# A change to a kernel

A Trainium2 kernel in Tile for eight cores. Each change is traced through the code before it is run; then its result is given, and at the end why.

## The reference

~~~python
import jax, jax.numpy as jnp
from jax import lax
import numpy as np
D_MODEL = 2048
BATCH = 1
SEQ = 256
DEPTH = 2
GRID_W = 64
MLA_HEADS = 8
Q_LORA = 512
KV_LORA = 512
QK_NOPE = 128
QK_ROPE = 64
V_HEAD = 128
ROPE_THETA = 10000.0
Q_BLOCK = 128
NA_HEADS = 8
NA_HEAD_DIM = 128
NA_KH = 8
NA_KW = 16
D_FF = 4 * D_MODEL
EPS = 1e-6
MLA_W = MLA_HEADS * V_HEAD
NA_W = NA_HEADS * NA_HEAD_DIM
IN_WIDTHS = (Q_LORA, KV_LORA, QK_ROPE, NA_W, NA_W, NA_W, D_MODEL, D_MODEL)
IN_SPLITS = tuple(int(v) for v in np.cumsum(IN_WIDTHS)[:-1])
IN_TOTAL = int(sum(IN_WIDTHS))
kernel_name = "hybrid_mla_natten_sqrelu_encoder"
def rmsnorm(x, g):
    xf = x.astype(jnp.float32)
    y = xf * lax.rsqrt(jnp.mean(xf * xf, axis=-1, keepdims=True) + EPS)
    return (y * g.astype(jnp.float32)).astype(x.dtype)
def rope(x, cos, sin):
    x1, x2 = jnp.split(x, 2, axis=-1)
    return jnp.concatenate([x1 * cos - x2 * sin, x2 * cos + x1 * sin], axis=-1)
def mla_attention(q_nope, q_pe, k_nope, k_pe, v):
    B, S, H, _ = q_nope.shape
    nblk = S // Q_BLOCK
    scale = (QK_NOPE + QK_ROPE) ** -0.5
    qn_b = q_nope.reshape(B, nblk, Q_BLOCK, H, QK_NOPE).transpose(1, 0, 2, 3, 4)
    qp_b = q_pe.reshape(B, nblk, Q_BLOCK, H, QK_ROPE).transpose(1, 0, 2, 3, 4)
    def block(args):
        qn, qp = args
        s = (jnp.einsum('bqhd,bkhd->bhqk', qn, k_nope)
             + jnp.einsum('bqhd,bkd->bhqk', qp, k_pe)).astype(jnp.float32) * scale
        p = jax.nn.softmax(s, axis=-1).astype(v.dtype)
        return jnp.einsum('bhqk,bkhd->bqhd', p, v)
    out = lax.map(block, (qn_b, qp_b))
    return out.transpose(1, 0, 2, 3, 4).reshape(B, S, H * V_HEAD)
def neighbourhood_attention(q, k, v, rpb):
    B, S, H, d = q.shape
    rows = S // GRID_W
    kh = min(NA_KH, rows)
    r = jnp.arange(rows)
    row_start = jnp.clip(r - kh // 2, 0, rows - kh)
    row_idx = row_start[:, None] + jnp.arange(kh)[None, :]
    c = jnp.arange(GRID_W)
    col_start = jnp.clip(c - NA_KW // 2, 0, GRID_W - NA_KW)
    col_ok = (c[None, :] >= col_start[:, None]) & (c[None, :] < col_start[:, None] + NA_KW)
    qg = q.reshape(B, rows, GRID_W, H, d)
    kg = k.reshape(B, rows, GRID_W, H, d)[:, row_idx]
    vg = v.reshape(B, rows, GRID_W, H, d)[:, row_idx]
    s = jnp.einsum('brqhd,brikhd->brhqik', qg, kg).astype(jnp.float32) * (d ** -0.5)
    dy = row_idx - r[:, None] + (NA_KH - 1)
    dx = jnp.clip(c[None, :] - c[:, None], -(NA_KW - 1), NA_KW - 1) + (NA_KW - 1)
    bias = rpb.astype(jnp.float32)[:, dy][..., dx]
    bias = bias.transpose(1, 0, 3, 2, 4)
    s = jnp.where(col_ok[:, None, :], s + bias[None], -jnp.inf)
    p = jax.nn.softmax(s.reshape(B, rows, H, GRID_W, kh * GRID_W), axis=-1)
    p = p.reshape(B, rows, H, GRID_W, kh, GRID_W).astype(v.dtype)
    out = jnp.einsum('brhqik,brikhd->brqhd', p, vg)
    return out.reshape(B, S, H * d)
def setup_float32(seed: int = 0) -> dict:
    key = jax.random.key(0)
    ks = jax.random.split(key, 16)
    f32 = jnp.float32
    def w(k, shape, fan_in):
        return jax.random.normal(k, shape, f32) * fan_in ** -0.5
    def gain(k, shape):
        return 1.0 + 0.01 * jax.random.normal(k, shape, f32)
    return {
        "x": jax.random.normal(ks[0], (BATCH, SEQ, D_MODEL), f32),
        "norm_mix": gain(ks[1], (DEPTH, D_MODEL)),
        "w_in": w(ks[2], (DEPTH, D_MODEL, IN_TOTAL), D_MODEL),
        "norm_qa": gain(ks[3], (DEPTH, Q_LORA)),
        "w_uq": w(ks[4], (DEPTH, Q_LORA, MLA_HEADS * (QK_NOPE + QK_ROPE)), Q_LORA),
        "norm_kva": gain(ks[5], (DEPTH, KV_LORA)),
        "w_ukv": w(ks[6], (DEPTH, KV_LORA, MLA_HEADS * (QK_NOPE + V_HEAD)), KV_LORA),
        "rpb": 0.02 * jax.random.normal(ks[7], (DEPTH, NA_HEADS, 2 * NA_KH - 1, 2 * NA_KW - 1), f32),
        "w_o_mla": w(ks[8], (DEPTH, MLA_W, D_MODEL), MLA_W),
        "w_o_na": w(ks[9], (DEPTH, NA_W, D_MODEL), NA_W),
        "w_out": w(ks[10], (DEPTH, D_MODEL, D_MODEL), D_MODEL),
        "norm_mlp": gain(ks[11], (DEPTH, D_MODEL)),
        "w_ff1": w(ks[12], (DEPTH, D_MODEL, D_FF), D_MODEL),
        "w_ff2": w(ks[13], (DEPTH, D_FF, D_MODEL), D_FF),
        "norm_final": gain(ks[14], (D_MODEL,)),
    }
def reference_float32(x, norm_mix, w_in, norm_qa, w_uq, norm_kva, w_ukv, rpb, w_o_mla, w_o_na,
              w_out, norm_mlp, w_ff1, w_ff2, norm_final):
    B, S, _ = x.shape
    pos = jnp.arange(S, dtype=jnp.float32)
    inv_freq = 1.0 / (ROPE_THETA ** (jnp.arange(0, QK_ROPE, 2, dtype=jnp.float32) / QK_ROPE))
    ang = pos[:, None] * inv_freq[None, :]
    cos = jnp.cos(ang).astype(x.dtype)
    sin = jnp.sin(ang).astype(x.dtype)
    for l in range(DEPTH):
        u = rmsnorm(x, norm_mix[l])
        proj = u @ w_in[l]
        c_q, c_kv, k_pe, q_na, k_na, v_na, gate_a, gate_b = jnp.split(proj, IN_SPLITS, axis=-1)
        q = (rmsnorm(c_q, norm_qa[l]) @ w_uq[l]).reshape(B, S, MLA_HEADS, QK_NOPE + QK_ROPE)
        kv = (rmsnorm(c_kv, norm_kva[l]) @ w_ukv[l]).reshape(B, S, MLA_HEADS, QK_NOPE + V_HEAD)
        q_nope, q_pe = q[..., :QK_NOPE], q[..., QK_NOPE:]
        k_nope, v = kv[..., :QK_NOPE], kv[..., QK_NOPE:]
        q_pe = rope(q_pe, cos[:, None, :], sin[:, None, :])
        k_pe = rope(k_pe, cos, sin)
        y_a = mla_attention(q_nope, q_pe, k_nope, k_pe, v) @ w_o_mla[l]
        hs = (B, S, NA_HEADS, NA_HEAD_DIM)
        y_b = neighbourhood_attention(q_na.reshape(hs), k_na.reshape(hs), v_na.reshape(hs), rpb[l]) @ w_o_na[l]
        merged = jax.nn.sigmoid(gate_a) * y_a + jax.nn.sigmoid(gate_b) * y_b
        x = x + merged @ w_out[l]
        h = rmsnorm(x, norm_mlp[l]) @ w_ff1[l]
        x = x + jnp.square(jax.nn.relu(h)) @ w_ff2[l]
    return rmsnorm(x, norm_final)
_drawn_inputs = setup_float32
def setup_float32(seed=0):
    import zlib
    import numpy as np
    out = dict(_drawn_inputs(seed))
    spreads = {}
    factors = {'norm_mix': 8.0,
     'norm_qa': 8.0,
     'norm_kva': 8.0,
     'rpb': 8.0,
     'norm_mlp': 4.886,
     'norm_final': 5.589}
    for name, (base, spread) in spreads.items():
        noise = np.random.default_rng([zlib.crc32(name.encode()), seed]).standard_normal(out[name].shape)
        drawn = base * np.exp(spread * noise) if base else spread * noise
        out[name] = __import__('jax').numpy.asarray(drawn.astype(out[name].dtype))
    for name, factor in factors.items():
        out[name] = (out[name] * factor).astype(out[name].dtype)
    return out
def setup_inputs():
    return {k: jnp.asarray(v).astype(jnp.bfloat16) for k, v in setup_float32(0).items()}
def reference(**inputs):
    out = reference_float32(**{k: v.astype(jnp.float32) for k, v in inputs.items()})
    return jax.tree.map(lambda v: v.astype(jnp.bfloat16), out)
~~~

## The kernel

This version passes the check below. Parts that the changes do not touch are left out, as marked.

~~~python
import numpy as np
import concourse.bass as bass
from concourse import mybir
BF = mybir.dt.bfloat16
HF = mybir.dt.float16
FP = mybir.dt.float32
ALU = mybir.AluOpType
AF = mybir.ActivationFunctionType
AX = mybir.AxisListType
SYNC = (mybir.DependencyClass.Sync, mybir.DependencyReason.SCHED_ONLY)
ALL = ("core_a", "core_b", "hbm")
GROUPS = [list(range(8))]
EPS = 1e-6
D = 2048
S = 256
DEPTH = 2
CHAIN = 3
def input_shard_spec():
    return {
        "w_uq": (None, None, ALL),
        "w_ukv": (None, None, ALL),
        "rpb": (None, ALL, None, None),
        "w_o_mla": (None, None, ALL),
# ... lines 24 to 30 stand in the diff
    inv = (1.0 / (10000.0 ** (np.arange(0, 64, 2, dtype=np.float32) / 64))).astype(np.float32)
    ang = (pos[:, None] * inv[None, :]).astype(np.float32)
    cos, sin = np.cos(ang), np.sin(ang)
    tq = np.concatenate([cos, cos, -sin, sin], axis=1).T
    nat = np.concatenate([cos, sin], axis=1).reshape(2, 128, 64).transpose(1, 0, 2)
# ... lines 36 to 41 left out
    jj = np.zeros((128, 128))
# ... lines 43 to 46 left out
def kernel(tc, ins, outs):
    nc = tc.nc
    out = outs[0]
    with (
        tc.sbuf_pool(name="const", bufs=1) as cst,
        tc.sbuf_pool(name="wts", bufs=1) as wp,
        tc.sbuf_pool(name="act", bufs=1) as ap,
        tc.sbuf_pool(name="tmp", bufs=1) as tp,
# ... lines 55 to 62 stand in the diff
    def sml(shape=(128, 512), dt=FP):
# ... lines 64 to 69 stand in the diff
    vpid = nc.vector.partition_id()
    xn = ap.tile([128, 2, D], BF, name="xn", tag="me")
    xin = ins["x"].rearrange("b (t p) d -> p (b t) d", p=128)
    for t in range(2):
        nc.sync.dma_start(out=xn[:, t], in_=xin[:, t])
# ... lines 75 to 86 stand in the diff
    idf = ctab[:, 448:576]
# ... lines 88 to 99 stand in the diff
        i = nc.sync.dma_start(out=dst, in_=src)
        if len(chain) >= CHAIN:
            tc.add_manual_dep(i.ins, chain[-CHAIN].ins.name, mybir.DependencyInfo(*SYNC), reason="weight stream")
        chain.append(i)
    wcols = {"c": (0, 128), "q": (1088, 128), "k": (2112, 128), "v": (3136, 128), "ga": (4160, 256), "gb": (6208, 256)}
    def load_in(l, names):
# ... lines 106 to 151 stand in the diff
    nc.sync.dma_start(out=xown[:], in_=xin[:, :, bass.ds(pid * 256, 256)])
    load_in(0, ["k", "v"])
    load_up(0)
    load_in(0, ["ga", "gb"])
    load_o(0)
# ... lines 157 to 166 stand in the diff
    def rsqrt_mean(dst, src, n, fac=None):
# ... lines 168 to 174 stand in the diff
        p = sml()
        mm(p[:, 0:128], onesf[:], dg[:], start=True, stop=True)
        nc.scalar.copy(out=dst, in_=p[:, 0:128])
    def sumsq_T(src, n, dst):
        sq = tmp([128, 256], FP, "sq", bufs=2)
        nc.scalar.activation(out=sq[:, 0:n * 128], in_=src, func=AF.Square)
        def fin():
            p = sml()
            for i in range(n):
                mm(p[:, 0:1], sq[:, i * 128:(i + 1) * 128], onesf[:, 0:1], start=(i == 0), stop=(i == n - 1))
            nc.vector.tensor_copy(out=dst, in_=p[:, 0:1])
        return fin
    def send(cc, dst, src, sem):
        inc = cc.remote_dma_broadcast_einops(dst, src, remote_sem=cc.sems[sem], repeat="R p f -> S p R f")
        cc.wait_inc(cc.sems[sem], inc, acquire=[dst])
    def total(dst, src):
        nc.vector.tensor_reduce(out=dst, in_=src.rearrange("p r o -> p (o r)"), axis=AX.X, op=ALU.add)
# ... lines 192 to 219 stand in the diff
        nc.vector.tensor_copy(out=own[:, 4 + 2 * l:6 + 2 * l], in_=gain[:, bass.ds(vpid * 2 + (32 + 16 * l), 2)])
        nc.vector.tensor_copy(out=own[:, 8 + l:9 + l], in_=gain[:, bass.ds(vpid + (64 + 8 * l), 1)])
    nc.vector.tensor_copy(out=jb[:], in_=ctab[:, 576:704])
    nc.gpsimd.dma_start(out=ctab[:, 0:448], in_=tabs[:, 0:448])
    v30 = tmp([30, 127], BF, "v30")
    nc.gpsimd.memset(v30[:], 0.0)
    nc.gpsimd.dma_start(out=v30[:, 48:79], in_=ins["rpb"].rearrange("l h a b -> (l h a) b"))
    skew = nc.dram_tensor("rpb_pad", [30 * 127], BF)
    nc.gpsimd.dma_start(out=skew[:].rearrange("(q f) -> q f", q=30), in_=v30[:])
    bias = cst.tile([128, DEPTH, 2, 4, 64], BF, name="bias")
    for l in range(DEPTH):
        for qy in range(4):
# ... lines 232 to 238 stand in the diff
        for c in range(2):
            nc.tensor.transpose(p[:, t, c], xown[:, t, c * 128:(c + 1) * 128], idb[:])
    nc.vector.tensor_copy(out=xT[:], in_=p[:])
    nc.vector.tensor_tensor(
# ... lines 243 to 254 stand in the diff
        last = l == DEPTH - 1
        def proj(p, wt, o, h):
            u = uk(h)
            for k in range(16):
                mm(p, wt[:, k, o:o + 128], u[:, k], start=(k == 0), stop=(k == 15))
# ... lines 260 to 266 stand in the diff
            ce, c2e, oen, oem = mix_tiles()
            block = tc.collective(replica_groups=GROUPS, shared_outs=[ce[:], c2e[:], oen[:], oem[:]], sems=7)
            cc = block.__enter__()
        def lat(h, cc):
# ... lines 271 to 284 stand in the diff
            proj(ps[:, 0:128], w[nm], 0, h)
            if rb[h] is None:
                nc.scalar.mul(d[:, h], ps[:, 0:128], sc)
            else:
                nc.vector.scalar_tensor_tensor(out=d[:, h], in0=ps[:, 0:128], scalar=sc, in1=rb[h], op0=ALU.mult, op1=ALU.mult)
        def na_v(h):
# ... lines 291 to 309 stand in the diff
                                    in1=r2[:, 0:32].unsqueeze(1).broadcast_to([128, 2, 32]), op=ALU.add)
            return kd
        def k_rope_T(kd, h):
            p = sml((128, 1024), HF)
            nc.tensor.transpose(p[:, 0:128], kd[:].rearrange("p a b -> p (a b)"), idh[:])
            nc.scalar.copy(out=kpe[:, h], in_=p[:, 0:128])
        def gate(g, h, c):
            ps = acc()
            proj(ps[:, 0:128], w["ga" if g == 0 else "gb"], c * 128, h)
            src = ps[:, 0:128]
            if rb[h] is not None:
                gr = tmp([128, 128], FP, "gr", bufs=2)
                nc.vector.tensor_tensor(out=gr[:], in0=src, in1=rb[h], op=ALU.mult)
                src = gr[:]
            nc.scalar.activation(out=th[g][h][:, c], in_=src, func=AF.Tanh, scale=0.5)
        def soft(s, scale, nm, t):
            st = tmp([128, 4], FP, f"st{nm}{t}")
            P = tmp([128, 256], HF, f"P{t}")
            nc.vector.reduce_max(out=st[:, 0:1], in_=s, axis=AX.X)
            if scale is None:
                sc = 1.0
                nc.vector.tensor_scalar(out=st[:, 1:2], in0=st[:, 0:1], scalar1=-1.0, scalar2=None, op0=ALU.mult)
            else:
                sc = scale
# ... lines 334 to 353 left out
        if l == 0:
            f0 = lat(0, cc)
            f1 = lat(1, cc)
            na_qk("q", 0)
            f0()
            na_qk("q", 1)
            f1()
            na_qk("k", 0)
# ... lines 362 to 378 stand in the diff
        for t in H:
            p = acc()
            mm(p[:, 0:256], jb[:], bias[:, l, t].rearrange("p y x -> p (y x)"), start=True, stop=False)
# ... lines 382 to 389 stand in the diff
        vm = tmp([128, 2, 128], HF, "vm")
        scq, pks, skd = [], [], []
        for h in H:
            pk, pq = acc(), sml()
            for j in range(4):
                mm(pq[:, 0:128], uq[:, j, 0:128], ce[:, h, j], start=(j == 0), stop=(j == 3))
            for j in range(4):
                mm(pq[:, 128:256], uq[:, j, 128:256], ce[:, h, j], start=(j == 0), stop=(j == 3))
            for j in range(4):
                mm(pk[:, 0:128], ukv[:, j, 0:128], ce[:, h, 4 + j], start=(j == 0), stop=(j == 3))
            for j in range(4):
                mm(pk[:, 128:256], ce[:, h, 4 + j], ukv[:, j, 128:256], start=(j == 0), stop=(j == 3))
            nc.scalar.copy(out=qnT[:, h], in_=pq[:, 0:128])
# ... lines 403 to 409 stand in the diff
                rsqrt_mean(sn[:], sn[:], 512, rbv[h])
                nc.vector.tensor_scalar(out=sn[:], in0=sn[:], scalar1=rbn[h], scalar2=None, op0=ALU.mult)
            skd.append(bcast_dg(sn[:, 1:2]))
            sq_ = tmp([128, 1], FP, f"scq{h}")
# ... lines 414 to 423 stand in the diff
            nc.vector.tensor_tensor(out=knT[:, h], in0=pks[h][:, 0:128], in1=skb[:], op=ALU.mult)
        op_ = tmp([128, 2, 2, 128], HF, "op")
        PT = [tp_(Pn[t], t) for t in H]
        for t in H:
            pv(PT[t], vn, op_[:, 0, t])
        send(cc, oen[:], op_[:, 0].rearrange("p a b -> p (a b)"), 4)
        pS = []
        for t in H:
            p = acc()
            mm(p[:, 0:256], qpT[:, t], kpe[:].rearrange("p a b -> p (a b)"), start=True, stop=False)
            mm(p[:, 0:256], qnT[:, t], knT[:].rearrange("p a b -> p (a b)"), start=False, stop=True)
            pS.append(p)
# ... lines 436 to 453 stand in the diff
            for c in range(2):
                for j in range(8):
                    mm(ps[:, c * 128:(c + 1) * 128], w["w_o_na"][:, j, c * 128:(c + 1) * 128], oen[:, j, h * 128:(h + 1) * 128],
                       start=(j == 0), stop=(j == 7))
            nc.vector.scalar_tensor_tensor(out=t2[:], in0=th[1][h][:], scalar=1.0, in1=ps[:, 0:256].rearrange("p (c t) -> p c t", c=2),
                                           op0=ALU.add, op1=ALU.mult)
            return t2
        def y_mla(h, t2, cc):
            ps = acc()
# ... lines 463 to 468 left out
            nc.vector.scalar_tensor_tensor(out=t1[:], in0=th[0][h][:], scalar=1.0, in1=ps[:, 0:256].rearrange("p (c t) -> p c t", c=2),
                                           op0=ALU.add, op1=ALU.mult)
            nc.vector.tensor_tensor(out=mg[:], in0=t1[:], in1=t2[:], op=ALU.add)
            send(cc, me[:, h].rearrange("p r c t -> p r (c t)"), mg[:].rearrange("p c t -> p (c t)"), h)
        def w_out(h, cc):
            ps = acc()
            for c in range(2):
                for r in range(8):
# ... lines 477 to 488 stand in the diff
                fin()
                send(cc, se[:, h], sx[:], 4 + h)
            return done
        def ff1(h, cc, hooks):
            for jj in range(4):
                for f in hooks.get(jj, ()):
                    f()
                ps = acc()
                for j2 in range(2):
                    for r in range(8):
# ... lines 499 to 538 stand in the diff
                    for c in range(2):
                        nc.tensor.transpose(p[:, c * 128:(c + 1) * 128], xT[:, t, c], idf)
                    nc.vector.tensor_copy(out=xnat[:, t], in_=p[:, 0:256])
# ... lines 542 to 622 stand in the diff
                    sf = tmp([128, 1], FP, f"sf{t}")
                    sq = tmp([128, 256], FP, "sq", bufs=2)
                    nc.scalar.activation(out=sq[:], in_=xnat[:, t], func=AF.Square, accum_out=sf[:])
# ... lines 626 to 637 stand in the diff
~~~

## The check

Each version is built for the chip and then run in the instruction-level simulator with its race detector on. The run must end, and the outputs must be finite and agree with the reference within bounds. A version can fail by a data race, a semaphore race, a deadlock, NaN or inf, wrong values, a read of memory that it has not written, or a refusal by the build. The simulator fills memory that was never written with NaN and refuses most reads of bytes that still belong to an earlier tile. Tile gives a tile its slot at its first write; tiles of one tag take their slots in the order in which the code first writes them, while other ready work may be reordered; a deadlock over slots is found when the kernel is built.

## Change 1, to the kernel above

~~~diff
--- before.py
+++ after.py
@@ -24,7 +24,7 @@
         "w_o_na": (None, None, ALL),
         "w_out": (None, None, ALL),
         "w_ff1": (None, None, ALL),
-        "w_ff2": (None, None, ALL),
+        "w_ff2": (None, ALL, None),
     }
 def _tables():
     pos = np.arange(S, dtype=np.float32)
@@ -55,8 +55,7 @@
         tc.psum_pool(name="acc", bufs=5) as pa,
         tc.psum_pool(name="sml", bufs=3) as pb,
     ):
-        with tc.manual_schedule(engines={mybir.EngineType.PE}):
-            _body(nc, tc, ins, out, cst, wp, ap, tp, pa, pb)
+        _body(nc, tc, ins, out, cst, wp, ap, tp, pa, pb)
 def _body(nc, tc, ins, out, cst, wp, ap, tp, pa, pb):
     def acc(shape=(128, 512), dt=FP):
         return pa.tile(list(shape), dt, name="acc", tag="acc")
@@ -64,6 +63,9 @@
         return pb.tile(list(shape), dt, name="sml", tag="sml")
     def tmp(shape, dt, name, bufs=1):
         return tp.tile(list(shape), dt, name=name, tag=name, bufs=bufs)
+    E = mybir.EngineType
+    region = tc.manual_schedule(engines={E.PE, E.DVE, E.Activation})
+    region.__enter__()
     mm = nc.tensor.matmul
     pid = nc.sync.partition_id()
     gpid = nc.gpsimd.partition_id()
@@ -75,12 +77,13 @@
     tabs = nc.inline_tensor(_tables(), name="tabs")
     ctab = cst.tile([128, 704], FP, name="ctab")
     nc.scalar.dma_start(out=ctab[:, 448:704], in_=tabs[:, 448:704])
-    grow = cst.tile([80, 128], BF, name="grow")
-    nc.scalar.dma_start(out=grow[0:32], in_=ins["norm_mix"].rearrange("l (k p) -> (l k) p", p=128))
-    nc.gpsimd.dma_start(out=grow[32:64], in_=ins["norm_mlp"].rearrange("l (k p) -> (l k) p", p=128))
+    growa = cst.tile([32, 128], BF, name="growa")
+    growb = cst.tile([48, 128], BF, name="growb")
+    nc.scalar.dma_start(out=growa[:], in_=ins["norm_mix"].rearrange("l (k p) -> (l k) p", p=128))
+    nc.gpsimd.dma_start(out=growb[0:32], in_=ins["norm_mlp"].rearrange("l (k p) -> (l k) p", p=128))
     for l in range(DEPTH):
-        nc.gpsimd.dma_start(out=grow[64 + 8 * l:68 + 8 * l], in_=ins["norm_qa"][l, :].rearrange("(k p) -> k p", p=128))
-        nc.gpsimd.dma_start(out=grow[68 + 8 * l:72 + 8 * l], in_=ins["norm_kva"][l, :].rearrange("(k p) -> k p", p=128))
+        nc.gpsimd.dma_start(out=growb[32 + 8 * l:36 + 8 * l], in_=ins["norm_qa"][l, :].rearrange("(k p) -> k p", p=128))
+        nc.gpsimd.dma_start(out=growb[36 + 8 * l:40 + 8 * l], in_=ins["norm_kva"][l, :].rearrange("(k p) -> k p", p=128))
     tq = ctab[:, 0:256]
     rnat = ctab[:, 256:384].rearrange("p (t f) -> p t f", t=2)
     maskt = ctab[:, 384:448]
@@ -88,12 +91,12 @@
     idh = cst.tile([128, 128], HF, name="idh")
     idb = cst.tile([128, 128], BF, name="idb")
     jb = cst.tile([128, 128], BF, name="jb")
-    nc.vector.tensor_copy(out=idh[:], in_=idf)
-    nc.vector.tensor_copy(out=idb[:], in_=idf)
     onesf = cst.tile([128, 128], FP, name="onesf")
     nc.vector.memset(onesf[:], 1.0)
     mh = cst.tile([128, 4], FP, name="mh")
     nc.vector.memset(mh[:], -0.5)
+    nc.vector.tensor_copy(out=idh[:], in_=idf)
+    nc.vector.tensor_copy(out=idb[:], in_=idf)
     W = [{} for _ in range(DEPTH)]
     chain = []
     def wdma(dst, src):
@@ -106,46 +109,43 @@
         win = ins["w_in"][l].rearrange("(k p) n -> p k n", p=128)
         for nm in names:
             base, n = wcols[nm]
-            wide = 192 if nm == "v" else n
+            wide = 136 if nm == "v" else n
             t = wp.tile([128, 16, wide], BF, name="wi_" + nm, tag="wi_" + nm)
             pieces = 4
             for i in range(pieces):
                 ks = slice(i * 16 // pieces, (i + 1) * 16 // pieces)
                 wdma(t[:, ks, 0:n], win[:, ks, bass.ds(pid * n + base, n)])
             if nm == "v":
-                wdma(t[:, :, 128:192], win[:, :, 1024:1088])
+                wdma(t[:, :, 128:136], win[:, :, bass.ds(pid * 8 + 1024, 8)])
             W[l][nm] = t
     def load_up(l):
         w = W[l]
         uq = wp.tile([128, 4, 256], BF, name="uq", tag="uq")
         s = ins["w_uq"][l].rearrange("(k p) n -> p k n", p=128)
         wdma(uq[:, :, 0:192], s)
-        wdma(uq[:, :, 192:224], s[:, :, 160:192])
-        wdma(uq[:, :, 224:256], s[:, :, 128:160])
         w["uq"] = uq
         w["ukv"] = wp.tile([128, 4, 256], BF, name="ukv", tag="ukv")
         wdma(w["ukv"][:], ins["w_ukv"][l].rearrange("(k p) n -> p k n", p=128))
     def load_o(l):
         w = W[l]
-        to = wp.tile([128, 16, 256], BF, name="ff", tag="ff", bufs=7)
+        to = wp.tile([128, 16, 256], BF, name="ff", tag="ff", bufs=8)
         w["w_o_na"], w["w_o_mla"] = to[:, 0:8], to[:, 8:16]
-        w["w_out"] = wp.tile([128, 16, 256], BF, name="ff", tag="ff", bufs=7)
+        w["w_out"] = wp.tile([128, 16, 256], BF, name="ff", tag="ff", bufs=8)
         for nm, k in (("w_o_na", 8), ("w_o_mla", 8), ("w_out", 16)):
             s = ins[nm][l].rearrange("(k p) n -> p k n", p=128)
             for i in range(k // 4):
                 wdma(w[nm][:, 4 * i:4 * i + 4], s[:, 4 * i:4 * i + 4])
     def load_ff1(l, q):
         s = ins["w_ff1"][l].rearrange("(k p) n -> p k n", p=128)
-        t = wp.tile([128, 16, 256], BF, name="ff", tag="ff", bufs=7)
+        t = wp.tile([128, 16, 256], BF, name="ff", tag="ff", bufs=8)
         for i in range(4):
             wdma(t[:, 4 * i:4 * i + 4], s[:, 4 * i:4 * i + 4, q * 256:(q + 1) * 256])
         W[l].setdefault("ff1", []).append(t)
     def load_ff2(l, q):
-        s = ins["w_ff2"][l].rearrange("(r j p) n -> p j r n", p=128, j=8)
-        t = wp.tile([128, 2, 8, 256], BF, name="ff", tag="ff", bufs=7)
-        for i in range(2):
-            for hh in range(2):
-                wdma(t[:, i, 4 * hh:4 * hh + 4], s[:, 2 * q + i, 4 * hh:4 * hh + 4])
+        s = ins["w_ff2"][l].rearrange("(j p) n -> p j n", p=128)
+        t = wp.tile([128, 8, 512], BF, name="ff", tag="ff", bufs=8)
+        for i in range(4):
+            wdma(t[:, 2 * i:2 * i + 2], s[:, 2 * i:2 * i + 2, q * 512:(q + 1) * 512])
         W[l].setdefault("ff2", []).append(t)
     load_in(0, ["c", "q"])
     xown = ap.tile([128, 2, 256], BF, name="xown", tag="xnat")
@@ -157,10 +157,13 @@
     for q in range(4):
         load_ff1(0, q)
     load_ff2(0, 0)
+    load_ff2(0, 1)
     gain = cst.tile([128, 80], FP, name="gain")
-    p = sml((128, 1024), BF)
-    nc.tensor.transpose(p[:, 0:80], grow[:], idb[0:80, 0:80])
-    nc.vector.tensor_copy(out=gain[:], in_=p[:, 0:80])
+    def gain_T(rows, n, o):
+        p = sml((128, 1024), BF)
+        nc.tensor.transpose(p[:, 0:n], rows[:], idb[0:n, 0:n])
+        nc.vector.tensor_copy(out=gain[:, o:o + n], in_=p[:, 0:n])
+    gain_T(growa, 32, 0)
     gmix = lambda l, c: own[:, 2 * l + c:2 * l + c + 1]
     gmlp = lambda l, c: own[:, 4 + 2 * l + c:5 + 2 * l + c]
     gc = lambda l: own[:, 8 + l:9 + l]
@@ -168,7 +171,7 @@
         nc.vector.tensor_scalar(out=dst, in0=src, scalar1=1.0 / n if fac is None else fac, scalar2=EPS, op0=ALU.mult, op1=ALU.add)
         nc.gpsimd.tensor_tensor(out=dst, in0=dst, in1=mh[:, 0:dst.free_size()], op=ALU.pow)
     def bcast_dg(nat):
-        dg = tmp([128, 128], FP, "dg", bufs=2)
+        dg = tmp([128, 128], FP, "dg", bufs=4)
         nc.vector.tensor_scalar(out=dg[:], in0=idf, scalar1=nat, scalar2=None, op0=ALU.mult)
         return dg
     def bcast_mm(dg, dst):
@@ -192,28 +195,45 @@
     ue = ap.tile([128, 2, 8, 2, 128], HF, name="ue", tag="ue")
     uk = lambda h: ue[:, h].rearrange("p r c t -> p (r c) t")
     xs = ap.tile([128, 2, D], HF, name="xs", tag="xe")
-    for t in range(2):
+    rn = [tmp([128, 1], FP, f"rn{t}") for t in range(2)]
+    def sq_part(t):
         ss = tmp([128, 2], FP, f"ss{t}")
-        rn = tmp([128, 1], FP, f"rn{t}")
         junk = ap.tile([128, D], HF, name="junk", tag="ce")
         CS = 1408
         nc.scalar.activation(out=junk[:, 0:CS], in_=xn[:, t, 0:CS], func=AF.Square, accum_out=ss[:, 0:1])
         nc.vector.scalar_tensor_tensor(out=junk[:, CS:D], in0=xn[:, t, CS:D], scalar=1.0, in1=xn[:, t, CS:D],
                                        op0=ALU.mult, op1=ALU.mult, accum_out=ss[:, 1:2])
-        nc.vector.tensor_tensor(out=rn[:], in0=ss[:, 0:1], in1=ss[:, 1:2], op=ALU.add)
-        rsqrt_mean(rn[:], rn[:], D)
+        return ss
+    def rs_part(t, ss):
+        nc.vector.tensor_tensor(out=rn[t][:], in0=ss[:, 0:1], in1=ss[:, 1:2], op=ALU.add)
+        rsqrt_mean(rn[t][:], rn[t][:], D)
+    def xs_part(t):
         for b in range(2):
             nc.vector.tensor_scalar(out=xs[:, t, b * 1024:(b + 1) * 1024], in0=xn[:, t, b * 1024:(b + 1) * 1024],
-                                    scalar1=rn[:], scalar2=None, op0=ALU.mult)
-        for b in range(2):
-            p = acc((128, 8, 128), HF)
-            for k in range(8):
-                nc.tensor.transpose(p[:, k], xs[:, t, (8 * b + k) * 128:(8 * b + k + 1) * 128], idh[:])
-            nd = 8 if b == 0 else 2
-            nc.vector.tensor_tensor(out=uk(t)[:, 8 * b:8 * b + nd], in0=p[:, 0:nd],
-                                    in1=gain[:, 8 * b:8 * b + nd].unsqueeze(2).broadcast_to([128, nd, 128]), op=ALU.mult)
-            for k in range(8 * b + nd, 8 * b + 8):
-                nc.scalar.activation(out=uk(t)[:, k], in_=p[:, k - 8 * b], func=AF.Copy, scale=gain[:, k:k + 1])
+                                    scalar1=rn[t][:], scalar2=None, op0=ALU.mult)
+    def t_part(t, b):
+        p = acc((128, 8, 128), HF)
+        for k in range(8):
+            nc.tensor.transpose(p[:, k], xs[:, t, (8 * b + k) * 128:(8 * b + k + 1) * 128], idh[:])
+        nd = 8 if b == 0 else 2
+        nc.vector.tensor_tensor(out=uk(t)[:, 8 * b:8 * b + nd], in0=p[:, 0:nd],
+                                in1=gain[:, 8 * b:8 * b + nd].unsqueeze(2).broadcast_to([128, nd, 128]), op=ALU.mult)
+        for k in range(8 * b + nd, 8 * b + 8):
+            nc.scalar.activation(out=uk(t)[:, k], in_=p[:, k - 8 * b], func=AF.Copy, scale=gain[:, k:k + 1])
+    s0 = sq_part(0)
+    rs_part(0, s0)
+    s1 = sq_part(1)
+    xs_part(0)
+    rs_part(1, s1)
+    t_part(0, 0)
+    xs_part(1)
+    t_part(0, 1)
+    t_part(1, 0)
+    t_part(1, 1)
+    region.__exit__(None, None, None)
+    region = tc.manual_schedule(engines={E.PE})
+    region.__enter__()
+    gain_T(growb, 48, 32)
     own = cst.tile([128, 10], FP, name="own")
     for l in range(DEPTH):
         nc.vector.tensor_copy(out=own[:, 2 * l:2 * l + 2], in_=gain[:, bass.ds(vpid * 2 + 16 * l, 2)])
@@ -232,7 +252,7 @@
             base = (l * 15 + 7 - qy) * 127
             v = skew[base:base + 4 * 127]
             src = bass.AP(tensor=v.tensor, offset=v.offset, ap=[[1, 64], [127, 4], [1, 64]])
-            nc.scalar.dma_start(out=bias[64 * (qy % 2):64 * (qy % 2) + 64, l, qy // 2], in_=src)
+            nc.sync.dma_start(out=bias[64 * (qy % 2):64 * (qy % 2) + 64, l, qy // 2], in_=src)
     xT = ap.tile([128, 2, 2, 128], FP, name="xT", tag="xT")
     p = sml((128, 2, 2, 128), BF)
     for t in range(2):
@@ -243,12 +263,14 @@
         out=bias[:].rearrange("p l t y x -> p (l t y) x"),
         in0=bias[:].rearrange("p l t y x -> p (l t y) x"),
         in1=maskt.unsqueeze(1).broadcast_to([128, 16, 64]), op=ALU.add)
+    rin = [None, None]
+    rinv = [None, None]
     rb = [None, None]
     rbn = [None, None]
     rbv = [None, None]
     H = (0, 1)
     def mix_tiles():
-        return (ap.tile([128, 2, 8, 128], HF, name="ce", tag="ce"), ap.tile([128, 2, 8, 1], FP, name="c2e", tag="c2e"),
+        return (ap.tile([128, 2, 8, 128], HF, name="ce", tag="ce"), ap.tile([128, 2, 8, 9], FP, name="c2e", tag="c2e"),
                 ap.tile([128, 8, 256], HF, name="oen", tag="oen"), ap.tile([128, 2, 8, 128], HF, name="oem", tag="oem"))
     for l in range(DEPTH):
         w = W[l]
@@ -260,7 +282,7 @@
         qa = tmp([128, 2, 128], HF, "na0")
         ka = tmp([128, 2, 128], HF, "na1")
         vn = tmp([128, 2, 128], HF, "vn")
-        kp = tmp([128, 2, 64], FP, "kp")
+        c2 = [tmp([128, 9], FP, f"c2{h}") for h in H]
         kpe = tmp([128, 2, 128], HF, "kpe")
         th = [[tmp([128, 2, 128], HF, f"th{g}{h}") for h in H] for g in "ab"]
         if l == 0:
@@ -271,14 +293,9 @@
             ps = acc()
             proj(ps[:, 0:128], w["c"], 0, h)
             cp = tmp([128, 128], HF, f"cp{h}")
-            c2 = tmp([128, 1], FP, f"c2{h}")
             nc.vector.tensor_scalar(out=cp[:], in0=ps[:, 0:128], scalar1=gc(l), scalar2=None, op0=ALU.mult)
             send(cc, ce[:, h], cp[:], 2 * h)
-            fin = sumsq_T(ps[:, 0:128], 1, c2[:])
-            def done():
-                fin()
-                send(cc, c2e[:, h], c2[:], 2 * h + 1)
-            return done
+            return sumsq_T(ps[:, 0:128], 1, c2[h][:, 0:1])
         def na_qk(nm, h):
             d, sc = (qa, 128 ** -0.5) if nm == "q" else (ka, 1.0)
             ps = acc()
@@ -291,19 +308,20 @@
             ps = acc()
             u = uk(h)
             for k in range(16):
-                mm(ps[:, 0:192], u[:, k], w["v"][:, k], start=(k == 0), stop=(k == 15))
+                mm(ps[:, 0:136], u[:, k], w["v"][:, k], start=(k == 0), stop=(k == 15))
             sc = 1.0 if rbn[h] is None else rbn[h]
+            nc.scalar.activation(out=c2[h][:, 1:9], in_=ps[:, 128:136], func=AF.Copy, scale=sc)
             nc.scalar.activation(out=vn[:, h], in_=ps[:, 0:128], func=AF.Copy, scale=sc)
-            nc.scalar.activation(out=kp[:, h], in_=ps[:, 128:192], func=AF.Copy, scale=sc)
+            send(cc, c2e[:, h], c2[h][:], 2 * h + 1)
         def k_rope(h):
             kd = tmp([128, 2, 64], HF, f"kd{h}")
             r1 = tmp([128, 64], FP, "r1")
             r2 = tmp([128, 64], FP, "r2")
-            cosn, sinn = rnat[:, h, 0:32], rnat[:, h, 32:64]
-            nc.vector.tensor_tensor(out=r1[:].rearrange("p (a b) -> p a b", a=2), in0=kp[:, h].rearrange("p (a b) -> p a b", a=2),
-                                    in1=cosn.unsqueeze(1).broadcast_to([128, 2, 32]), op=ALU.mult)
-            nc.vector.tensor_tensor(out=r2[:].rearrange("p (a b) -> p a b", a=2), in0=kp[:, h].rearrange("p (a b) -> p a b", a=2),
-                                    in1=sinn.unsqueeze(1).broadcast_to([128, 2, 32]), op=ALU.mult)
+            four = lambda x: x.rearrange("p (a r i) -> p a r i", a=2, r=4)
+            kp = c2e[:, h, :, 1:9].rearrange("p (a r) i -> p a r i", a=2)
+            for dst, o in ((r1, 0), (r2, 32)):
+                tab = rnat[:, h, o:o + 32].rearrange("p (r i) -> p r i", r=4).unsqueeze(1).broadcast_to([128, 2, 4, 8])
+                nc.vector.tensor_tensor(out=four(dst[:]), in0=kp, in1=tab, op=ALU.mult)
             nc.vector.tensor_tensor(out=kd[:, :, 0:32], in0=r1[:, 0:32].unsqueeze(1).broadcast_to([128, 2, 32]),
                                     in1=r2[:, 32:64].unsqueeze(1).broadcast_to([128, 2, 32]), op=ALU.subtract)
             nc.vector.tensor_tensor(out=kd[:, :, 32:64], in0=r1[:, 32:64].unsqueeze(1).broadcast_to([128, 2, 32]),
@@ -362,17 +380,28 @@
             na_qk("k", 1)
             na_v(0)
             na_v(1)
+            for h in H:
+                rt, rbt = tmp([128, 1], FP, f"rin{h}"), tmp([128, 128], FP, f"rin0{h}")
+                nc.vector.reciprocal(out=rt[:], in_=rn[h][:])
+                bcast_mm(bcast_dg(rn[h][:]), rbt[:])
+                rin[h], rinv[h] = rbt[:], rt[:]
         else:
+            factor, factor_mm = fac
             f0 = lat(0, cc)
+            factor_mm(0, factor(0))
             na_qk("q", 0)
             f0()
-            after_lat()
             na_qk("k", 0)
+            fin_b = res_b()
             na_v(0)
+            gate(0, 0, 0)
+            fin_b()
+            gate(0, 0, 1)
+            gate(1, 0, 0)
             f1 = lat(1, cc)
+            factor_mm(1, factor(1))
             na_qk("q", 1)
             f1()
-            after_q()
             na_qk("k", 1)
             na_v(1)
         pS = []
@@ -382,8 +411,9 @@
             mm(p[:, 0:256], qa[:, t], ka[:].rearrange("p a b -> p (a b)"), start=False, stop=True)
             pS.append(p)
         Pn = [soft(pS[t][:, 0:256], None, "n", t) for t in H]
-        kd = [k_rope(h) for h in H]
         uq, ukv = w["uq"], w["ukv"]
+        nc.vector.tensor_copy(out=uq[:, :, 192:224], in_=uq[:, :, 160:192])
+        nc.vector.tensor_copy(out=uq[:, :, 224:256], in_=uq[:, :, 128:160])
         knT = tmp([128, 2, 128], HF, "knT")
         qnT = tmp([128, 2, 128], HF, "qnT")
         qpT = tmp([128, 2, 128], HF, "qpT")
@@ -403,7 +433,7 @@
             nc.vector.tensor_tensor(out=qpT[:, h], in0=pq[:, 128:256], in1=tq[:, h * 128:(h + 1) * 128], op=ALU.mult)
             pks.append(pk)
             sn = tmp([128, 2], FP, f"sn{h}")
-            nc.vector.tensor_reduce(out=sn[:], in_=c2e[:, h].rearrange("p (g r) o -> p g (r o)", g=2), axis=AX.X, op=ALU.add)
+            nc.vector.tensor_reduce(out=sn[:], in_=c2e[:, h, :, 0].rearrange("p (g r) -> p g r", g=2), axis=AX.X, op=ALU.add)
             if rb[h] is None:
                 rsqrt_mean(sn[:], sn[:], 512)
             else:
@@ -414,10 +444,14 @@
             nc.vector.tensor_scalar(out=sq_[:], in0=sn[:, 0:1], scalar1=192 ** -0.5, scalar2=None, op0=ALU.mult)
             scq.append(sq_[:])
             nc.scalar.activation(out=vm[:, h], in_=pk[:, 128:256], func=AF.Copy, scale=sn[:, 1:2])
-        gate(0, 0, 0)
+        kd = [k_rope(h) for h in H]
+        if l == 0:
+            gate(0, 0, 0)
+            gate(0, 0, 1)
+        else:
+            gate(1, 0, 1)
         for h in H:
             k_rope_T(kd[h], h)
-        gate(0, 0, 1)
         for h in H:
             skb = tmp([128, 128], FP, "skb", bufs=2)
             bcast_mm(skd[h], skb[:])
@@ -436,18 +470,21 @@
         Pm = [soft(pS[t][:, 0:256], scq[t], "m", t) for t in H]
         gate(0, 1, 0)
         gate(0, 1, 1)
-        gate(1, 0, 0)
+        if l == 0:
+            gate(1, 0, 0)
         PT = [tp_(Pm[t], t) for t in H]
         for t in H:
             pv(PT[t], vm, op_[:, 1, t])
             send(cc, oem[:, t], op_[:, 1, t], 5 + t)
-        gate(1, 0, 1)
+        if l == 0:
+            gate(1, 0, 1)
         gate(1, 1, 0)
         block.__exit__(None, None, None)
         me = ap.tile([128, 2, 8, 2, 128], HF, name="me", tag="me")
-        xe = ap.tile([128, 2, 8, 2, 128], BF, name="xe", tag="xe")
+        xe = ap.tile([128, 2, 8, 2, 128], HF, name="xe", tag="xe")
         se = ap.tile([128, 2, 8, 1], FP, name="se", tag="se")
-        he = ap.tile([128, 2, 4, 8, 2, 128], BF, name="he", tag="he")
+        hs = [tmp([128, 8, 128], HF, f"hs{h}") for h in H]
+        yr = [ap.tile([128, 8, 256], HF, name=f"yr{h}", tag=f"yr{h}") for h in H]
         def y_na(h):
             t2 = tmp([128, 2, 128], FP, f"t2{h}")
             ps = acc()
@@ -477,12 +514,12 @@
                     for ci in range(2):
                         mm(ps[:, c * 128:(c + 1) * 128], w["w_out"][:, 2 * r + ci, c * 128:(c + 1) * 128], me[:, h, r, ci],
                            start=(r == 0 and ci == 0), stop=(r == 7 and ci == 1))
-            xg = tmp([128, 2, 128], BF, f"xg{h}")
+            xg = tmp([128, 2, 128], HF, f"xg{h}")
             sx = tmp([128, 1], FP, f"sx{h}")
             nc.vector.scalar_tensor_tensor(out=xT[:, h], in0=ps[:, 0:256].rearrange("p (c t) -> p c t", c=2), scalar=0.5, in1=xT[:, h],
                                            op0=ALU.mult, op1=ALU.add)
-            nc.vector.tensor_scalar(out=xg[:, 0], in0=xT[:, h, 0], scalar1=gmlp(l, 0), scalar2=None, op0=ALU.mult)
-            nc.scalar.activation(out=xg[:, 1], in_=xT[:, h, 1], func=AF.Copy, scale=gmlp(l, 1))
+            for c in range(2):
+                nc.vector.scalar_tensor_tensor(out=xg[:, c], in0=xT[:, h, c], scalar=gmlp(l, c), in1=rin[h], op0=ALU.mult, op1=ALU.mult)
             send(cc, xe[:, h].rearrange("p r c t -> p r (c t)"), xg[:].rearrange("p c t -> p (c t)"), 2 + h)
             fin = sumsq_T(xT[:, h].rearrange("p c t -> p (c t)"), 2, sx[:])
             def done():
@@ -499,40 +536,68 @@
                         for ci in range(2):
                             mm(ps[:, j2 * 128:(j2 + 1) * 128], w["ff1"][jj][:, 2 * r + ci, j2 * 128:(j2 + 1) * 128], xe[:, h, r, ci],
                                start=(r == 0 and ci == 0), stop=(r == 7 and ci == 1))
-                hs = tmp([128, 256], BF, f"hs{jj}")
                 zr = tmp([128, 256], FP, "zr", bufs=2)
-                nc.scalar.activation(out=zr[:], in_=ps[:, 0:256], func=AF.Relu)
-                nc.vector.tensor_tensor(out=hs[:], in0=zr[:], in1=zr[:], op=ALU.mult)
-                send(cc, he[:, h, jj].rearrange("p r a t -> p r (a t)"), hs[:], 6 + 4 * h + jj)
+                nc.scalar.activation(out=zr[:], in_=ps[:, 0:256], func=AF.Relu, scale=0.25)
+                nc.vector.tensor_tensor(out=hs[h][:, 2 * jj:2 * jj + 2].rearrange("p j t -> p (j t)"), in0=zr[:], in1=zr[:], op=ALU.mult)
+        def ff2_part(h, r):
+            ps = acc()
+            wt = w["ff2"][r // 2]
+            o = 256 * (r % 2)
+            if last:
+                for j in range(8):
+                    mm(ps[:, 0:256], hs[h][:, j], wt[:, j, o:o + 256], start=(j == 0), stop=(j == 7))
+            else:
+                for c in range(2):
+                    for j in range(8):
+                        mm(ps[:, c * 128:(c + 1) * 128], wt[:, j, o + c * 128:o + c * 128 + 128], hs[h][:, j],
+                           start=(j == 0), stop=(j == 7))
+            if r % 2:
+                nc.vector.tensor_copy(out=ys[h][:, r], in_=ps[:, 0:256])
+            else:
+                nc.scalar.copy(out=ys[h][:, r], in_=ps[:, 0:256])
+        def exchange(h, cc, sem):
+            inc = cc.remote_dma_broadcast_einops(yr[h][:], ys[h][:], remote_sem=cc.sems[sem], rearrange="R P S F -> S P R F")
+            cc.wait_inc(cc.sems[sem], inc, acquire=[yr[h][:]])
+        def fold(h):
+            ps = acc()
+            for r in range(8):
+                mm(ps[:, 0:256], idh[:], yr[h][:, r], start=(r == 0), stop=(r == 7))
+            return ps
         rm = [tmp([128, 1], FP, f"rm{h}") for h in H]
         rm2 = [tmp([128, 1], FP, f"rm2{h}") for h in H]
         ri = [tmp([128, 1], FP, f"ri{h}") for h in H]
+        ys = [tmp([128, 8, 256], HF, f"ys{h}") for h in H]
+        rf2 = [tmp([128, 128], FP, f"rf2{h}") for h in H] if not last else None
         rmb = [tmp([128, 128], FP, f"rmb{h}") for h in H] if not last else None
         xnat = ap.tile([128, 2, 256], FP, name="xnat", tag="xnat") if last else None
-        with tc.collective(replica_groups=GROUPS, shared_outs=[me[:], xe[:], se[:], he[:]], sems=14) as cc:
+        with tc.collective(replica_groups=GROUPS, shared_outs=[me[:], xe[:], se[:]], sems=6) as cc:
             ta = y_na(0)
             y_mla(0, ta, cc)
             gate(1, 1, 1)
             tb = y_na(1)
             y_mla(1, tb, cc)
-            load_ff2(l, 1)
+            load_ff2(l, 2)
             f0 = w_out(0, cc)
             f1 = w_out(1, cc)
-            load_ff2(l, 2)
+            load_ff2(l, 3)
             if not last:
-                load_in(l + 1, ["c", "ga"])
+                load_in(l + 1, ["c", "q", "k", "v"])
+                load_up(l + 1)
+                load_in(l + 1, ["ga", "gb"])
             dgs = []
             def stats():
                 for h in H:
                     total(rm[h][:], se[:, h])
                     rsqrt_mean(rm[h][:], rm[h][:], D)
-                    nc.vector.tensor_tensor(out=rm2[h][:], in0=rm[h][:], in1=rm[h][:], op=ALU.mult)
+                    nc.vector.tensor_tensor(out=rm2[h][:], in0=rm[h][:], in1=rinv[h], op=ALU.mult)
+                    nc.vector.tensor_scalar(out=rm2[h][:], in0=rm2[h][:], scalar1=rm2[h][:], scalar2=16.0, op0=ALU.mult, op1=ALU.mult)
                     if not last:
                         nc.vector.reciprocal(out=ri[h][:], in_=rm[h][:])
-                        dgs.append(bcast_dg(rm[h][:]))
+                        dgs.append((bcast_dg(rm[h][:]), bcast_dg(rm2[h][:])))
             def rm_bcast():
                 for h in H:
-                    bcast_mm(dgs[h], rmb[h][:])
+                    bcast_mm(dgs[h][0], rmb[h][:])
+                    bcast_mm(dgs[h][1], rf2[h][:])
             def to_nat():
                 for t in H:
                     p = sml()
@@ -542,81 +607,76 @@
             ff1(0, cc, {1: [f0, f1]})
             stats()
             ff1(1, cc, {1: [to_nat] if last else [rm_bcast]})
-        load_ff2(l, 3)
         if not last:
-            load_in(l + 1, ["q", "k", "v"])
-            load_up(l + 1)
-            load_in(l + 1, ["gb"])
             load_o(l + 1)
             load_ff1(l + 1, 0)
+            load_ff1(l + 1, 1)
         se = ap.tile([128, 2, 8, 1], FP, name="se2", tag="se2")
         if not last:
             ue = ap.tile([128, 2, 8, 2, 128], HF, name="ue", tag="ue")
-            fins, pend = [], {}
             ce, c2e, oen, oem = mix_tiles()
-            block = tc.collective(replica_groups=GROUPS, shared_outs=[ue[:], se[:], ce[:], c2e[:], oen[:], oem[:]], sems=11)
+            block = tc.collective(replica_groups=GROUPS, shared_outs=[yr[0][:], yr[1][:], ue[:], se[:], ce[:], c2e[:], oen[:], oem[:]], sems=13)
             cc = block.__enter__()
             def factor(h):
-                rn, rv = tmp([128, 1], FP, f"rbn{h}"), tmp([128, 1], FP, f"rbv{h}")
+                rn, rv, rt = tmp([128, 1], FP, f"rbn{h}"), tmp([128, 1], FP, f"rbv{h}"), tmp([128, 1], FP, f"rin{h}")
                 total(rn[:], se[:, h])
                 rsqrt_mean(rn[:], rn[:], D)
+                nc.vector.reciprocal(out=rt[:], in_=rn[:])
                 nc.vector.tensor_tensor(out=rn[:], in0=rn[:], in1=ri[h][:], op=ALU.mult)
                 dg = bcast_dg(rn[:])
                 nc.vector.tensor_scalar(out=rv[:], in0=rn[:], scalar1=rn[:], scalar2=1.0 / 512, op0=ALU.mult, op1=ALU.mult)
-                rbn[h], rbv[h] = rn[:], rv[:]
+                rbn[h], rbv[h], rinv[h] = rn[:], rv[:], rt[:]
                 return dg
             def factor_mm(h, dg):
                 rbt = tmp([128, 128], FP, f"rb{h}")
                 bcast_mm(dg, rbt[:])
                 rb[h] = rbt[:]
-            for h in H:
-                rmbb = rmb[h][:].unsqueeze(1).broadcast_to([128, 2, 128])
-                ps = acc()
-                n = 0
-                for c in range(2):
-                    for j in range(8):
-                        for r in range(8):
-                            mm(ps[:, c * 128:(c + 1) * 128], w["ff2"][j // 2][:, j % 2, r, c * 128:(c + 1) * 128],
-                               he[:, h, j // 2, r, j % 2], start=(j == 0 and r == 0), stop=(j == 7 and r == 7))
-                        n += 1
-                        if h == 1 and n == 4:
-                            fins[0]()
-                        if h == 1 and n == 13:
-                            factor_mm(0, factor(0))
+                nc.vector.tensor_tensor(out=rmb[h][:], in0=rmb[h][:], in1=rbt[:], op=ALU.mult)
+                rin[h] = rmb[h][:]
+            def residual(h):
+                ps = fold(h)
                 y = tmp([128, 2, 128], FP, "y")
                 us = tmp([128, 2, 128], HF, f"mg{h}")
                 sx = tmp([128, 1], FP, f"sx{h}")
-                nc.vector.tensor_tensor(out=y[:], in0=ps[:, 0:256].rearrange("p (c t) -> p c t", c=2), in1=rmbb, op=ALU.mult)
-                nc.vector.tensor_tensor(out=y[:], in0=y[:], in1=rmbb, op=ALU.mult)
+                nc.vector.tensor_tensor(out=y[:], in0=ps[:, 0:256].rearrange("p (c t) -> p c t", c=2),
+                                        in1=rf2[h][:].unsqueeze(1).broadcast_to([128, 2, 128]), op=ALU.mult)
                 nc.vector.tensor_tensor(out=xT[:, h], in0=y[:], in1=xT[:, h], op=ALU.add)
                 for c in range(2):
                     nc.vector.scalar_tensor_tensor(out=us[:, c], in0=xT[:, h, c], scalar=gmix(l + 1, c), in1=rmb[h][:],
                                                    op0=ALU.mult, op1=ALU.mult)
                 send(cc, ue[:, h].rearrange("p r c t -> p r (c t)"), us[:].rearrange("p c t -> p (c t)"), 7 + 2 * h)
                 fin = sumsq_T(xT[:, h].rearrange("p c t -> p (c t)"), 2, sx[:])
-                def done(h=h, sx=sx, fin=fin, cc=cc):
+                def done():
                     fin()
                     send(cc, se[:, h], sx[:], 8 + 2 * h)
-                fins.append(done)
-            for q in range(1, 4):
+                return done
+            for r in range(8):
+                ff2_part(0, r)
+            exchange(0, cc, 11)
+            for r in range(8):
+                if r == 4:
+                    fin_a = residual(0)
+                ff2_part(1, r)
+                if r == 6:
+                    fin_a()
+            exchange(1, cc, 12)
+            res_b = lambda: residual(1)
+            fac = (factor, factor_mm)
+            for q in range(2, 4):
                 load_ff1(l + 1, q)
             load_ff2(l + 1, 0)
-            def after_lat():
-                fins[1]()
-            def after_q():
-                factor_mm(1, factor(1))
+            load_ff2(l + 1, 1)
         else:
             gf = tmp([128, 256], BF, "gf")
             nc.gpsimd.dma_start(out=gf[:], in_=ins["norm_final"][bass.ds(gpid * 256, 256)].partition_broadcast(128))
             fe = ap.tile([128, 2, 8, 256], BF, name="fe", tag="ue")
             fin = ap.tile([128, 2, D], BF, name="fin", tag="xe")
-            with tc.collective(replica_groups=GROUPS, shared_outs=[fe[:], se[:]], sems=4) as cc:
-                for t in H:
-                    ps = acc()
-                    for j in range(8):
-                        for r in range(8):
-                            mm(ps[:, 0:256], he[:, t, j // 2, r, j % 2], w["ff2"][j // 2][:, j % 2, r, :],
-                               start=(j == 0 and r == 0), stop=(j == 7 and r == 7))
+            with tc.collective(replica_groups=GROUPS, shared_outs=[yr[0][:], yr[1][:], fe[:], se[:]], sems=6) as cc:
+                for r in range(8):
+                    ff2_part(0, r)
+                exchange(0, cc, 4)
+                def finish(t):
+                    ps = fold(t)
                     nc.vector.scalar_tensor_tensor(out=xnat[:, t], in0=ps[:, 0:256], scalar=rm2[t][:], in1=xnat[:, t],
                                                    op0=ALU.mult, op1=ALU.add)
                     fs = tmp([128, 256], BF, f"fs{t}")
@@ -626,12 +686,19 @@
                     nc.vector.tensor_tensor(out=fs[:], in0=xnat[:, t], in1=gf[:], op=ALU.mult)
                     send(cc, fe[:, t], fs[:], 2 * t)
                     send(cc, se[:, t], sf[:], 2 * t + 1)
+                for r in range(8):
+                    if r == 4:
+                        finish(0)
+                    ff2_part(1, r)
+                exchange(1, cc, 5)
+                finish(1)
             for t in H:
                 rf = tmp([128, 1], FP, f"rf{t}")
                 total(rf[:], se[:, t])
                 rsqrt_mean(rf[:], rf[:], D)
                 fl = fe[:, t].rearrange("p r f -> p (r f)")
-                nc.vector.tensor_scalar(out=fin[:, t, 0:1280], in0=fl[:, 0:1280], scalar1=rf[:], scalar2=None, op0=ALU.mult)
-                nc.scalar.activation(out=fin[:, t, 1280:2048], in_=fl[:, 1280:2048], func=AF.Copy, scale=rf[:])
-                nc.sync.dma_start(out=out[0, t * 128:(t + 1) * 128, 0:1280], in_=fin[:, t, 0:1280])
-                nc.scalar.dma_start(out=out[0, t * 128:(t + 1) * 128, 1280:2048], in_=fin[:, t, 1280:2048])
+                nc.vector.tensor_scalar(out=fin[:, t, 0:1664], in0=fl[:, 0:1664], scalar1=rf[:], scalar2=None, op0=ALU.mult)
+                nc.scalar.activation(out=fin[:, t, 1664:2048], in_=fl[:, 1664:2048], func=AF.Copy, scale=rf[:])
+                nc.sync.dma_start(out=out[0, t * 128:(t + 1) * 128, 0:1664], in_=fin[:, t, 0:1664])
+                nc.scalar.dma_start(out=out[0, t * 128:(t + 1) * 128, 1664:2048], in_=fin[:, t, 1664:2048])
+    region.__exit__(None, None, None)
~~~

### Trace

1. The diff, in order.
- `w_ff2` becomes row-sharded.
- The manual region first covers PE, DVE and Activation, then PE only.
- `grow` splits into `growa` (32 rows) and `growb` (48 rows).
- Memsets move ahead of the identity copies.
- `wi_v` narrows from 192 to 136 columns, and uq's rotated columns are no longer loaded by DMA.
- Tag `ff` goes from 7 to 8 slots; `ff2` tiles become [128,8,512]; `dg` gets 4 buffers.
- The prologue is split into `sq_part`, `rs_part`, `xs_part` and `t_part`.
- Bias DMAs move to sync.
- `c2e` widens to 9 columns carrying the k_pe shards.
- New lists `rin` and `rinv`; `xg` is scaled by `rin`; `xe` and `hs` become HF.
- `he` is replaced by `ys`, `yr`, `exchange` and `fold`.
- The layer boundary gets `residual`, `res_b` and `fac`, part of it called in the next layer.
- The last layer gets `finish`, and the output split moves to 1664.

2. Gains. `growa` fills gain columns 0..31. `gain_T(growb, 48, 32)` fills 32..79: mlp at 32..63, qa at 64+8l, kva at 68+8l. The reads `vpid * 2 + (32 + 16 * l)` and `vpid + (64 + 8 * l)` still match, and these copies come after `gain_T(growb, 48, 32)`. `t_part` needs only columns 0..15, written by the first transpose. Its identity `idb` is copied before it in DVE order.

3. Prologue under three ordered engines. DVE runs the square tail 0, the sum 0 and the scaling before its `pow` (which is on GpSimd), the square tail 1, xs 0, and so on. Could the second `junk` (tag `ce`, one slot) wait on something later? Its first write, on ACT, needs only the two accesses to junk 0, which precede it on both engines. PE transposes t0 after `xs_part(0)`. No cycle appears.

4. `ff` slots. Layer 0 first writes are to, w_out, ff1 x4, ff2 0 and 1, which is eight. `load_ff2(0,2)` takes the slot of `to`, whose last reader is `y_mla(1)`; `load_ff2(0,3)` takes w_out's. `load_o(1)` and `load_ff1(1,0..1)` take the four ff1 slots, last read in `ff1(1,...)`. `load_ff1(1,2..3)` and `load_ff2(1,0..1)` take ff2 0..3, last read by `ff2_part(1,7)`, emitted before. Each wait points backward. The bias loads on sync precede any blocked load in code order.

5. Space. The removed `he` held 2*4*8*2*128*2 = 32768 bytes per partition. Added are one ff slot (8192), two `yr` (8192), two `ys` (8192), two `hs` (4096, less the old four at 512) and small tiles. Net use falls.

6. Semaphores. The first block uses 0..6 of 7. The merge block uses 0,1 (`mg`), 2,3 (`xe`), 4,5 (`se`) of 6. The layer-1 block has 0..6, 7..10 for `ue` and `se`, 11 and 12 for the exchanges, of 13. The last uses 0..3, 4, 5 of 6. Every index is used once per block. The semantics of the `rearrange=` form are not printed.

7. k_pe through `c2e`. Core r sends columns 8r..8r+7. `"p (a r) i -> p a r i"` with a=2 gives 32-column halves, and the table is split r=4, i=8. The sum reads column 0 only. Column 0 is written by `fin` and 1:9 by the ACT copy before the send in `na_v`. In layer 1, `f0()` precedes `na_v(0)` and `f1()` precedes `na_v(1)`.

8. uq. `uq[:, :, 192:224]` copies 160:192 and 224:256 copies 128:160, the swap the old DMAs made, before the `pq` matmuls. Closed.

9. Scaling. ff1 gives (0.25·h·rin/rm)², so the factor must be 16·(rm/rin)². The code forms rm·rinv, squares it through its own scalar and multiplies by 16. For layer 1, `rin` is rmb·rb = rm·(rn/rm) = rn, and `rinv` is 1/rn, taken before `rn` is multiplied by `ri`. Consistent.

10. Deferred closures. `factor`, `factor_mm` and `residual` are defined in the layer-0 pass, but some calls run in the l=1 pass. Which names have been rebound by then? `se` is still se2, since the merge tile is made later. `ri`, `rmb` and `rf2` are rebound only after `block.__exit__`. `cc` and `ue` belong to the still-open block. `yr` is also rebound only later. These hold.

11. What of `l`? `residual` contains `scalar=gmix(l + 1, c)`, and `l` is the loop variable of `_body`, read at call time. `residual(0)` runs at r == 4 with l = 0: `gmix(1, c)` is own[:, 2+c], norm_mix of layer 1. Correct.

12. `res_b = lambda: residual(1)` is called by `fin_b = res_b()` in the `else:` branch, when `for l in range(DEPTH)` has set l = 1. There `gmix(2, c)` is `own[:, 4 + c:5 + c]`. The line `own[:, 4 + 2 * l:6 + 2 * l]` at l = 0 filled these columns with norm_mlp of layer 0. Neither `residual` nor the lambda binds `l`. The replaced code computed `us` inline while l was 0.

13. Consequence. The columns exist and are written, so nothing is unwritten or out of bounds. For tokens 128..255, layer 1's `ue` carries the gain norm_mlp[0], about 4.886, instead of norm_mix[1], about 8: a ratio near 0.61, plus different per-channel noise. The latents are renormalised, but q_na, k_na, v_na, k_pe and both gates are not. The neighbourhood logits, with spread of tens, shrink by 0.61 or 0.37 for these rows and keys, so near one-hot softmaxes shift. Keys of these tokens also reach the other half. The final norm does not remove this. `rinv` and `rin` do not depend on the gain and cannot compensate.

14. Remaining places. `finish` uses `rm2[t]` per partition in natural layout, as before. `fold` multiplies HF by HF into one bank of 256 columns. The 1664 split covers 2048 on both engines.

15. Weighing: no printed line shows a race, a cycle or a refusal. The late-bound `l` in `residual(1)` is certain on every schedule and yields finite wrong numbers for half the tokens. The forecast is a mismatch with the reference.

Verdict before the run: it gives wrong values (chance of passing: 5 in 100).

### Result

The version gave wrong values.

~~~text
AssertionError: relative error 1.903854e-01 > 2e-2
assert 0.19038544566513457 < 0.02
~~~

## Trying a fix

Step 12 found this fault. The message's 1.903854e-01 against 2e-2 is the finite mismatch expected when `res_b()` runs `residual(1)` at l = 1 and reads own columns 4 and 5 instead of 2 and 3. The definition must keep the l of layer 0.

~~~diff
--- before.py
+++ after.py
@@ -634,5 +634,5 @@
                 nc.vector.tensor_tensor(out=rmb[h][:], in0=rmb[h][:], in1=rbt[:], op=ALU.mult)
                 rin[h] = rmb[h][:]
-            def residual(h):
+            def residual(h, l=l):
                 ps = fold(h)
                 y = tmp([128, 2, 128], FP, "y")
~~~

The default argument is evaluated while l is 0, so both calls of `residual` read `gmix(1, c)`, the columns of norm_mix[1]. No tile, semaphore or instruction count changes, hence no new space, race or deadlock risk. The other deferred names still hold their layer-0 objects until `block.__exit__`. What remains is a second numerical fault, for instance in the layout of the exchange or the fp16 range of the partial sums, that the first one hid; the printed algebra shows none. Chance of passing: 93 in 100.

The patched version passed the check.

The run confirms that the late-read `l` was the only fault the check could see; the hidden numerical fault named in the forecast did not appear. The patched version was not run on a chip. The patch cures the fault and gives up nothing: `residual(1)` still runs in the next layer's pass, between its matmuls. Another place for it is `res_b = lambda: residual(1)`, if the layer is bound there when the lambda is defined and passed on to `residual` as an argument; a plain `l` in the lambda's body would be read just as late.

## Why change 1 failed

The deciding rule is Python's late binding, seen in the code: a closure reads an enclosing variable when it is called. The replaced code computed `us` inline while l was still 0, and that protected it. The emitted instruction itself names the wrong column of `own`, so a chip would compute the same wrong values (not run).

The trace in hindsight. The forecast was right, by the real cause, and steps 11 and 12 decided it. Step 13's ratio, 4.886/8 = 0.61, recounts correctly, and its square is 0.37. Step 5 recounts correctly too: two `hs` tiles [128, 8, 128] of 2 bytes are 4096 and the old four [128, 256] tiles were 512 each, 2048 in all, so `hs` grows by 2048, and the terms it lists sum to a fall of 6144 bytes. The patched version bears out steps 3, 4 and 9 and settles the point left open in step 6: slots, semaphore slots, the unprinted `rearrange=` form and the scaling all stand in it unchanged.

To carry over. When inline code in a Python loop becomes a closure that is called later, in the same iteration or in another, list every loop variable and rebound name it reads, and work out each one's value at the call, not at the definition.
